# A change to a kernel

A Trainium2 kernel in raw Bass. Each change is traced through the code before it is run; then its result is given, and at the end why.

## The inputs

From the reference program:

~~~python
D_MODEL = 1024
BATCH = 1
SEQ = 256
DEPTH = 4
N_MIXERS = 3
MEM_LEN = 256
BLOCK = 128
ROPE_THETA = 10000.0
NEG = -1e30
LN_EPS = 1e-5
RMS_EPS = 1e-6
A_HEADS = 16
A_KV_HEADS = 4
A_HEAD_DIM = 64
A_WINDOW = 128
LRU_WIDTH = D_MODEL
LRU_BLOCKS = 4
LRU_BLOCK_W = LRU_WIDTH // LRU_BLOCKS
LRU_CONV = 4
LRU_C = 8.0
C_HEADS = 8
C_NOPE = 128
C_ROPE = 64
C_V = 128
C_Q_RANK = 384
C_KV_RANK = 256
X_HEADS = 4
X_HEAD_DIM = D_MODEL // X_HEADS
D_FF = 2816
FFN_CONV = 3
ALPHA = (2.0 * DEPTH) ** 0.25
BETA = (8.0 * DEPTH) ** -0.25
N_A = (DEPTH + 2) // 3
N_B = (DEPTH + 1) // 3
N_C = DEPTH // 3
DEPTH_2 = 2
HEAD_DIM = 64
N_HEADS_TOTAL = D_MODEL // HEAD_DIM
N_MEM_HEADS = 4
N_MIX_HEADS = N_HEADS_TOTAL - N_MEM_HEADS
D_MIX = N_MIX_HEADS * HEAD_DIM
D_MEMQ = N_MEM_HEADS * HEAD_DIM
MEM_TOKENS = 256
CONV_WIDTH = 3
Q_BLOCK = 128
DILATED_BRANCHES = ((128, 1), (512, 4), (2048, 16))
N_MIXERS_2 = 2
N_A_LAYERS = (DEPTH_2 + 1) // 2
N_B_LAYERS = DEPTH_2 // 2
NORM_EPS = 1e-6
def setup_inputs(seed=0):
    out = dict(first_inputs(seed))
    for name, value in second_inputs(seed + 1).items():
        if name != "x":
            out[name + "_2"] = value
    return out
def setup_inputs(seed=0):
    import zlib
    import numpy as np
    out = dict(_drawn_inputs(seed))
    spreads = {}
    factors = {'a_sinks': 4.158,
     'b_conv_b': 6.776,
     'b_b_rgate': 8.0,
     'b_b_igate': 8.0,
     'c_q_norm': 8.0,
     'c_kv_norm': 8.0,
     'f_conv_b': 8.0,
     'norm_mem_2': 4.576,
     'conv_b_2': 2.719}
    for name, (base, spread) in spreads.items():
        noise = np.random.default_rng([zlib.crc32(name.encode()), seed]).standard_normal(out[name].shape)
        drawn = base * np.exp(spread * noise) if base else spread * noise
        out[name] = __import__('jax').numpy.asarray(drawn.astype(out[name].dtype))
    for name, factor in factors.items():
        out[name] = (out[name] * factor).astype(out[name].dtype)
    return out
~~~

## The kernel

This version passes the check below. Parts that the changes do not touch are left out, as marked.

~~~python
from contextlib import ExitStack
import concourse.bass as bass
from concourse import mybir
F32 = mybir.dt.float32
F32R = mybir.dt.float32r
ACT = mybir.ActivationFunctionType
ALU = mybir.AluOpType
AX = mybir.AxisListType.X
P = 128
SEQ = 256
TB = SEQ // P
D = 1024
KT = D // P
# ... lines 14 to 18 left out
FF = 2816
FT = FF // P
TAPS = 3
A_HEADS, A_KV, HD = 16, 4, 64
C_HEADS, C_NOPE, C_ROPE, C_V, C_QR, C_KVR = 8, 128, 64, 128, 384, 256
X_HEADS, X_HD = 4, 256
LRU_TAPS, LRU_C = 4, 8.0
# ... lines 26 to 30 left out
RING = 8
AHEAD = 4
BANK = 512
SIGNALS = (
# ... lines 35 to 48 left out
    "base",
# ... lines 50 to 72 left out
class Memory:
    def __init__(self, nc, ctx, t):
        sbuf = lambda name, shape, dt=F32: ctx.enter_context(nc.sbuf_tensor(name, shape, dt))
        self.raw = sbuf("w_raw", [P, RAW, UNIT])
        self.hi = sbuf("w_hi", [P, RING, UNIT], F32R)
        self.lo = sbuf("w_lo", [P, RING, UNIT], F32R)
        self.psum = ctx.enter_context(nc.psum_tensor("psum", [P, 8, BANK], F32))
# ... lines 80 to 92 left out
        self.qt = sbuf("qt", [P, KT, SEQ])
# ... lines 94 to 106 left out
    def parameters(self, t, sbuf):
        tile = lambda ap: ap.rearrange("t (m p) -> (t m) p", p=P)
        vec = lambda ap: ap.rearrange("(m p) -> m p", p=P)
        batches, self.col = [], {}
        half = (TAPS + 1) * 2 * FT // 2
        for name, w, b, depth in (("f", t["f_conv_w"], t["f_conv_b"], DEPTH),
                                  ("g", t["conv_w_2"], t["conv_b_2"], DEPTH_2)):
            for l in range(depth):
                taps = tile(w[l])
                batches.append(((name, l), [taps[0:half]]))
                batches.append((None, [taps[half:TAPS * 2 * FT], vec(b[l])]))
# ... lines 118 to 122 left out
        for j, (name, parts) in enumerate(batches):
            if name is not None:
                self.col[name] = at
# ... lines 126 to 131 left out
    def cols(self, name, off, n=1):
        a = self.col[name] + off
# ... lines 134 to 149 left out
def down_tiles(q):
    return {2: (), 3: (0, 1), FT: (FT - 2, FT - 1)}.get(q, (q - 2,))
class Attention:
    def __init__(self, heads, per, tiles, mask, scale, sink=False, decay=False):
        self.heads, self.per, self.tiles = heads, per, tiles
        self.mask, self.scale, self.sink, self.decay = mask, scale, sink, decay
# ... lines 156 to 191 left out
class Engine:
    def __init__(self, nc, m, s, t, counts):
# ... lines 194 to 196 left out
        self.unit = 0
        self.limit = None
        self.tag = self.x = self.h = "start"
    def up(self, ins, name, *which):
        ins.then_inc(self.s[name], 1)
        n = self.made[name] = self.made.get(name, 0) + 1
        self.counts[(name, *which)] = (name, n)
        return n
# ... lines 205 to 210 left out
    def wait_ge(self, *which):
        if self.dry:
            return
        name, n = self.counts[which]
        if n > self.passed.get(name, 0):
            self.passed[name] = n
            self.eng.wait_ge(self.s[name], n)
# ... lines 218 to 394 left out
class Sync(Engine):
    def unit_in(self, src):
        u = self.unit
# ... lines 398 to 411 left out
        self.unit += 1
# ... lines 413 to 421 left out
        self.eng = self.nc.sync
# ... lines 423 to 477 left out
    def out_finish(self, part, scale, key):
# ... lines 479 to 508 left out
    def feed_forward(self, params, silu_half, memory):
        name, l = params
        w = self.t["f_w_up" if name == "f" else "w_up_2"][l]
        up = rows(w)
# ... lines 513 to 516 left out
        for m in range(2, FT + 1):
            if m < FT:
                for half in range(2):
                    c = (half * FT + m) * P
# ... lines 521 to 528 left out
class Tensor(Engine):
    def start(self):
        self.eng = self.nc.tensor
# ... lines 532 to 537 left out
    def take(self, k, n):
        self.wait_ge("w_lo", self.unit)
        s = self.unit % RING
        self.unit += 1
# ... lines 542 to 547 left out
        self.eng.matmul(out, stat[0], mov[0], start=first, stop=False)
        self.eng.matmul(out, stat[0], mov[1], start=False, stop=False)
        return self.eng.matmul(out, stat[1], mov[0], start=False, stop=last)
# ... lines 551 to 556 left out
    def feature_out(self, out, unit, operand=None):
        hi, lo = unit
# ... lines 559 to 566 left out
        units = [self.take(KT, P) for _ in ks]
# ... lines 568 to 581 left out
    def project_tokens(self, what, ks, n, by="kept", part=None):
# ... lines 583 to 587 left out
        for u in range(first, last):
            unit = self.take(kn, n)
            for b in range(TB):
                ins = self.token_products(ks[b], n, b, u, unit)
# ... lines 592 to 595 left out
    def token_products(self, k, n, b, u, unit):
        hi, lo = unit
# ... lines 598 to 603 left out
    def project_blocks(self, what, ks, n, by="kept"):
        units = []
# ... lines 606 to 614 left out
        for u, unit in enumerate(units):
            ins = self.token_products(ks[1], n, 1, u, unit)
# ... lines 617 to 681 left out
    def sliding_start(self, j):
        m = self.m
        kw = A_KV * HD
        half = lambda h: lambda b, i: m.tok[:, b, h * BANK + i * P:h * BANK + (i + 1) * P]
        self.project_blocks("q0", (6, 7), BANK, "rotated")
        self.project_tokens("k", (4, 5), kw, "rotated")
        self.turn_tokens("q0", half(1), 4, (0, 1))
        self.project_tokens("v", (6, 7), kw, part=(0, 1))
        self.turn_tokens("k", half(0), A_KV, (2, 3))
# ... lines 691 to 694 left out
        def score(h, b, out):
            return self.eng.matmul(out, m.qt[:, h // 2, b * P:(b + 1) * P],
# ... lines 697 to 741 left out
    def latent_start(self):
# ... lines 743 to 747 left out
        for u in range(KT // 2):
            if u == 3:
                self.turn_latent()
            unit = self.take(2, C_QR)
            for b in range(TB):
                ins = self.token_products(ks[b], C_QR, b, u, unit)
# ... lines 754 to 776 left out
        def score(h, b, out):
            tb, n = slice(b * P, (b + 1) * P), out.shape[1]
            self.eng.matmul(out, m.qt[:, h, tb], m.kt[:, h, 0:n], start=True, stop=False)
# ... lines 780 to 824 left out
    def cross_start(self, l):
# ... lines 826 to 829 left out
        def score(h, b, out):
            for q in range(per):
                ins = self.eng.matmul(out, m.qt[:, per * h + q, b * P:(b + 1) * P], m.mem_kt[:, per * h + q, :],
# ... lines 833 to 923 left out
    def out_finish(self, part, scale, key):
        for b in range(TB):
            self.claim(b + 2)
        units = []
# ... lines 928 to 948 left out
    def sums_to(self, part, scale, key):
# ... lines 950 to 955 left out
    def feed_forward(self, params, silu_half, memory):
        m = self.m
        def up_half(q, half):
            k = TILE_BANKS[q % 4]
            if half == 0:
                self.claim(k)
            self.used(self.feature_out(m.pair(k)[:, half, :], self.take(KT, P)), "made", self.tag, q)
            self.free[k] = ("conv", self.tag, q)
        def turned_tile(q):
            k = TILE_BANKS[q % 4]
            self.claim(k)
            for half in range(2):
                for b in range(TB):
                    self.wait_ge("kept", self.tag, "first", b)
                    c = (2 * half + q) * P
                    ins = self.eng.transpose(m.pair(k)[:, half, b * P:(b + 1) * P], m.n_tok[:, b, c:c + P],
# ... lines 972 to 974 left out
        def down_part(q, unit, b, c, first, last):
            cs, tb = slice(c * BANK, (c + 1) * BANK), slice(b * P, (b + 1) * P)
            stat = [x[:, q % 2, tb] for x in m.hid]
            for x, y in ((0, 0), (0, 1), (1, 0)):
                ins = self.eng.matmul(m.psum[:, b + 2 * c, :], stat[x], unit[y][:, 0, cs],
# ... lines 980 to 986 left out
        for q in range(3, FT):
            for half in range(2):
                up_half(q, half)
            for r in down_tiles(q):
                unit = self.take(1, D)
                self.wait_ge("hid", self.tag, r)
                for b in range(TB):
                    for c in range(2):
                        if r == 0:
                            self.claim(b + 2 * c)
                        ins = down_part(r, unit, b, c, r == 0, False)
                self.used(ins, "down", self.tag, r)
        units = [self.take(1, D) for _ in range(2)]
        for b in range(TB):
            for c in range(2):
                for q in (FT - 2, FT - 1):
                    self.wait_ge("hid", self.tag, q)
                    ins = down_part(q, units[q - FT + 2], b, c, False, q == FT - 1)
# ... lines 1005 to 1014 left out
    def forgetting_start(self):
# ... lines 1016 to 1039 left out
        def score(h, b, out):
            self.eng.matmul(out, m.qt[:, h // 2, b * P:(b + 1) * P], m.mixer_keys(h)[:, 0:out.shape[1]],
# ... lines 1042 to 1058 left out
    def dilated_start(self):
# ... lines 1060 to 1068 left out
        def score(h, b, out):
            return self.eng.matmul(out, m.qt[:, h // 2, b * P:(b + 1) * P], m.mixer_keys(h)[:, 0:out.shape[1]],
# ... lines 1071 to 1082 left out
class Splitter(Engine):
    total = 0
    split_next = 0
    def units(self, n=1):
        for _ in range(n):
            self.unit += 1
            last = min(self.unit - 1 + AHEAD, self.total - 1)
            if self.limit is not None:
                last = min(last, self.limit)
            while self.split_next <= last:
                self.split(self.split_next)
                self.split_next += 1
    def units_of(self, n):
        self.units(KT // (2 if n > 256 else 4 if n > P else KT))
class Scalar(Splitter):
    def split(self, u):
        s = u % RING
        slot, n = self.counts.get(("w_landed", u), (u % RAW, 0))
        self.eng.wait_ge(self.s.landed[slot], n)
        if u >= RING:
            self.wait_ge("w_used", u - RING)
        self.up(self.eng.copy(self.m.hi[:, s, :], self.m.raw[:, u % RAW, :]), "w_hi", u)
    def keep(self, copies, *which, scale=None):
        for dst, src in copies:
            if scale is None:
                ins = self.eng.copy(dst, src)
            else:
                ins = self.eng.activation(dst, src, ACT.Copy, scale=scale)
# ... lines 1111 to 1116 left out
    def project_features(self, what, tiles, dst, scale=None):
        m = self.m
        self.units(2)
        for a, k in enumerate((4, 5)):
            self.wait_ge("made", self.tag, what, a)
            self.keep(self.copies(dst, m.psum[:, k:k + 1, 0:SEQ], a, 1), what, a, scale=scale)
        for j in range(2, tiles, 2):
            self.units(2)
            self.wait_ge("made", self.tag, what, j)
            self.keep(self.copies(dst, m.pair(4 + (j // 2 + 1) % 4), j, 2), what, j, scale=scale)
# ... lines 1127 to 1151 left out
    def turn_tokens(self, what, dst, tiles, ks, scale=None):
        for j in range(0, tiles, 2):
            nt = min(2, tiles - j)
            self.wait_ge("turned", self.tag, what, j)
            self.keep(self.copies(dst, self.m.pair(ks[j // 2])[:, 0:nt, :], j, nt), what + "_t", j, scale=scale)
    def start(self):
        self.eng = self.nc.scalar
# ... lines 1159 to 1172 left out
    def sliding_start(self, j):
# ... lines 1174 to 1177 left out
        self.turn_tokens("q0", m.qt[:, 0:4, :], 4, (0, 1), SLIDING.scale)
# ... lines 1179 to 1183 left out
    def keep_query_half(self):
        self.turn_tokens("q1", self.m.qt[:, 4:8, :], 4, (0, 1), SLIDING.scale)
    def recurrent_block(self):
# ... lines 1187 to 1189 left out
        gate, u = m.qt, m.kt
# ... lines 1191 to 1196 left out
        self.up(self.eng.activation(ab, ab, ACT.Exp, scale=-1.0), "act", self.tag, "lam_exp")
        def conv_tiles(blk):
            for i in (2 * blk, 2 * blk + 1):
                self.units()
                self.wait_ge("made", self.tag, "u", i)
                self.up(self.eng.activation(u[:, i, :], m.psum[:, 4 + i % 2, 0:SEQ], ACT.Identity,
                                            scale=lru((LRU_TAPS - 1) * KT + i), bias=lru(conv_b + i)),
                        "base", self.tag, i)
        def sigmoids(blk):
            for q, (dst, bias) in enumerate(((r, b_r), (ig, b_i))):
                self.units()
                self.wait_ge("made", self.tag, "sig", blk, q)
                for a in range(2):
                    jt = 2 * blk + a
                    ins = self.eng.activation(dst[:, jt, :], m.pair(6 + q)[:, a, :], ACT.Sigmoid,
                                              bias=lru(bias + jt))
                self.up(ins, "kept", self.tag, "sig", blk, q)
        def decays(q):
# ... lines 1215 to 1217 left out
            for j in range(h.start, h.stop):
                ins = self.eng.activation(th[:, j, :], r[:, j, :], ACT.Tanh, scale=pos[:, j:j + 1])
            self.up(ins, "act", self.tag, "tanh", q)
            self.wait_ge("act", self.tag, "tanh", q)
            for j in range(h.start, h.stop):
                ins = self.eng.activation(r[:, j, :], r[:, j, :], ACT.Exp, scale=neg[:, j:j + 1])
# ... lines 1224 to 1252 left out
    def rms(self, what, src, width, col):
        squares = self.m.e[:].rearrange("p a b n -> p (a b n)")
        for b in range(TB):
            ins = self.eng.activation(squares[:, b * D:b * D + width], src(b), ACT.Square, scale=width ** -0.5,
                                      accum_out=self.m.norm[:, col + b:col + b + 1])
        self.up(ins, "squared", self.tag, what)
    def latent_start(self):
        m = self.m
        c_kv = C_KVR + C_ROPE
        lat = lambda c0, n: (lambda b: m.tok[:, b, c0:c0 + n])
        self.project_tokens("ckv", (6, 7), c_kv, lat(C_QR, c_kv))
        self.wait_ge("kept", self.tag, "ckv", 1)
        self.rms("ckv", lat(C_QR, C_KVR), C_KVR, 12)
        self.units(3)
        self.split_banks("ckv", m.hid, 2)
        self.wait_ge("vec", self.tag, "zeroed")
        self.wait_ge("turned", self.tag, "kr", 0)
        self.keep(self.copies(lambda i: m.krt[:, i, :], m.psum[:, 5:6, 0:SEQ], 0, 1), "kr_t", 0)
        self.units(1)
        self.wait_ge("made", self.tag, "cq")
        for b in range(TB):
            self.keep([(m.tok[:, b, 0:C_QR], m.psum[:, 2 + b, 0:C_QR])], "cq", b)
        self.wait_ge("kept", self.tag, "cq", 1)
        self.wait_ge("squared", self.tag, "ckv")
        self.rms("cq", lat(0, C_QR), C_QR, 8)
        for g in range(2):
            self.latent_keys(g)
            self.keep_latent_keys(g)
        self.split_banks("cq", m.xt, 3)
        self.units(2)
        for g in range(2):
            self.latent_query(g)
            self.keep_latent_query(g)
        self.turn_tokens("qr", m.qrt, C_HEADS // 2, (0, 1), LATENT.scale)
    def latent_keys(self, g):
        self.units()
    latent_query = latent_keys
    def keep_latent_keys(self, g):
        m = self.m
        ks = (2, 3) if g == 1 else (0, 1)
        self.wait_ge("made", self.tag, "k", g)
        self.keep([(m.kt[:, 2 * g:2 * g + 2, :], m.pair(ks[0]))], "k", g)
        self.wait_ge("made", self.tag, "v", g)
        self.keep([(m.v[:, :, g * 2 * C_V:(g + 1) * 2 * C_V], m.pair(ks[1]))], "v", g)
    def keep_latent_query(self, g):
        self.wait_ge("made", self.tag, "q", g)
        self.keep([(self.m.qt[:, 2 * g:2 * g + 2, :], self.m.pair(4 + g))], "q", g, scale=LATENT.scale)
    def cross_start(self, l):
        self.keep_first()
    def cross_query(self, j, a):
        self.units()
    def keep_cross_queries(self):
        for j in range(2):
            self.keep_cross_query(j)
    def keep_cross_query(self, j):
        self.wait_ge("made", self.tag, "q", j)
        self.keep([(self.m.qt[:, 2 * j:2 * j + 2, :], self.m.pair((4, 6, 0, 1)[j]))], "q", j)
    def output(self, group):
        self.wait_ge("valued", self.tag, group.g)
        src = self.m.pair(group.value_bank())[:, 0:group.of.tiles, :]
        self.up(self.eng.copy(self.m.xt[0][:, group.ts, :], src), "x_hi", self.tag, "out", group.tile0)
    def exponentials(self, group):
        m, a, s = self.m, group.of, group.g % 2
        keys = KEYS[a.mask]
        nm, sm = (m.stat[:, s, q, 0:a.per * TB] for q in (1, 2))
        self.wait_ge("shift", self.tag, group.g)
        if a.sink:
            es = m.small[:, s, 0:a.per * TB]
            self.eng.activation(es, es, ACT.Exp)
        for i in range(a.per):
            src = m.e[:, s, i, :] if a.mask else m.psum[:, group.score_bank(i), :]
            for b in range(TB):
                ins = self.eng.activation(
                    m.e[:, s, i, keys[b]], src[:, keys[b]], ACT.Exp,
                    bias=nm[:, TB * i + b:TB * i + b + 1], scale=1.0 if a.mask else a.scale,
                    accum_out=sm[:, TB * i + b:TB * i + b + 1])
        self.up(ins, "exps", self.tag, group.g)
    def probabilities(self, group):
        m, s, width = self.m, group.g % 2, WIDTH[group.of.mask]
        for i, h in enumerate(group.heads):
            self.wait_ge("probs_turned", self.tag, h)
            if self.pt_read[s] is not None:
                self.wait_ge(*self.pt_read[s])
            self.up(self.eng.copy(m.pt[:, s, i, 0:width], m.psum[:, group.turn_bank(i), 0:width]),
                    "probs", self.tag, h)
        self.pt_read[s] = ("valued", self.tag, group.g)
    def sum_unit(self, j, bs=(0, 1)):
        if 0 in bs:
# ... lines 1341 to 1349 stand in the diff
        part(1, 1)
        self.split_half(key, 0, 1)
        for h in range(2):
            self.split_half(key, 1, h)
    def squares(self, b, c):
        m = self.m
        self.wait_ge("added", self.tag, b, c)
        self.up(self.eng.activation(m.e[:, b, c, :], m.x_tok[:, b, c * BANK:(c + 1) * BANK], ACT.Square,
                                    scale=D ** -0.5, accum_out=m.norm[:, 16 + 2 * b + c:17 + 2 * b + c]),
                "squared", self.tag, "x", b, c)
    add_part = squares
    def last_squares(self, b):
        m = self.m
        self.wait_ge("normed", self.tag, "norm", b, 1)
        for c in range(2):
            ins = self.eng.activation(m.e[:, b, c, :], m.x_tok[:, b, c * BANK:(c + 1) * BANK], ACT.Square,
                                      scale=D ** -0.5, accum_out=m.norm[:, 16 + 2 * b + c:17 + 2 * b + c])
        self.up(ins, "squared", self.tag, "x", b, 1)
    def norm_finish_last(self):
        for b in range(TB):
            self.last_squares(b)
    def feed_forward(self, params, silu_half, memory):
        m = self.m
        col = lambda o: m.par[:, m.col[params] + o:m.col[params] + o + 1]
        def tile(q):
            s = q % 2
            out = [m.pair(TILE_BANKS[q % 4])[:, half, :] for half in range(2)]
# ... lines 1377 to 1387 stand in the diff
            self.wait_ge("prod", self.tag, q)
            if q >= 2:
                self.wait_ge("down", self.tag, q - 2)
            self.up(self.eng.copy(m.hid[0][:, s, :], m.kt[:, 2 + s, :]), "hid_hi", self.tag, q)
        self.keep_first()
# ... lines 1393 to 1403 stand in the diff
            for c in range(2):
                part(b, c)
        if key is not None:
            self.split_turned(key)
    def second_memory_norm(self, l):
        self.wait_ge("mem2_in", self.tag)
        self.rms("mem", lambda b: self.m.tok[:, b, :], D, 12)
    def second_memory_features(self):
        self.split_turned((self.tag, "mem"))
    def second_memory(self, l):
        m = self.m
        self.wait_ge("vec", "mem_zeroed")
        self.project_features("k", D_MEMQ // P, lambda i: m.mem_kt[:, i, :])
        self.project_tokens("mv", (6, 7), D_MEMQ, lambda b: m.mem_v[:, b, 0:D_MEMQ])
    def forgetting_start(self):
        m = self.m
        ab = m.small[:, 1, :]
        self.units_of(MIX_HEADS)
        self.wait_ge("vec", self.tag, "f_abs")
        self.up(self.eng.activation(ab, ab, ACT.Exp, scale=-1.0), "act", self.tag, "f_exp")
        self.project_tokens("v0", (6, 7), BANK, lambda b: m.v[:, b, 0:BANK])
        self.project_tokens("v1", (2, 3), D_MIX - BANK, lambda b: m.v[:, b, BANK:D_MIX])
        self.memory_queries()
        self.keep_memory_queries()
        self.wait_ge("vec", self.tag, "zeroed")
        for g in range(3):
            self.forgetting_tiles(g)
            self.keep_forgetting_tiles(g)
        self.turn_tokens("c", m.krt, 1, (7,))
    def forgetting_tiles(self, g):
        self.units(2)
    def keep_forgetting_tiles(self, g):
        m = self.m
        src = m.pair((1, 4, 5, 0, 1, 0)[g])
        self.wait_ge("made", self.tag, "qk", g)
        self.eng.activation(m.qt[:, g, :], src[:, 0, :], ACT.Copy, scale=HD ** -0.5)
        self.keep([(m.mixer_keys(2 * g + h)[h * HD:(h + 1) * HD, :], src[h * HD:(h + 1) * HD, 1, :])
                   for h in range(2)], "qk", g)
    def dilated_start(self):
        m = self.m
        self.units_of(BANK)
        self.units_of(BANK)
        self.wait_ge("vec", self.tag, "zeroed")
        self.turn_tokens("q0", m.qt[:, 0:4, :], 4, (0, 1), DILATED.scale)
        self.project_tokens("v0", (4, 5), BANK, lambda b: m.v[:, b, 0:BANK])
        self.turn_tokens("k0", m.mixer_keys, 4, (2, 3))
        self.project_tokens("v1", (6, 7), D_MIX - BANK, lambda b: m.v[:, b, BANK:D_MIX])
    def late_queries(self):
        self.units_of(D_MIX - BANK)
    late_keys = late_queries
    def keep_late_queries(self):
        self.turn_tokens("q1", self.m.qt[:, 4:6, :], 2, (0,), DILATED.scale)
    def keep_late_keys(self):
        self.turn_tokens("k1", lambda i: self.m.mixer_keys(8 + i), 2, (1,))
    def memory_queries(self):
        self.units(2)
    def keep_memory_queries(self):
        self.wait_ge("made", self.tag, "qm", 0)
        self.keep([(self.m.qrt[:, 0:2, :], self.m.pair(0))], "qm", 0)
class Vector(Splitter):
    fill_first = Engine.nothing
    def fill_last(self, fill, c):
        fill(self, c)
    def split(self, u):
        s = u % RING
        self.wait_ge("w_hi", u)
        self.up(self.eng.tensor_tensor(self.m.lo[:, s, :], self.m.raw[:, u % RAW, :],
                                       self.m.hi[:, s, :].bitcast(F32), ALU.subtract), "w_lo", u)
    def step(self, ins, *which):
        return self.up(ins, "vec", *which)
    def after(self, n):
        if n > self.passed.get("vec", 0):
            self.passed["vec"] = n
            self.eng.wait_ge(self.s["vec"], n)
    def low(self, dst, src, hi, tag, what, j, nt):
        self.wait_ge("x_hi", tag, what, j)
        n = self.up(self.eng.tensor_tensor(dst, src, hi.bitcast(F32), ALU.subtract), "ready", (tag, what), j)
        for a in range(nt):
            self.call("ready", n, "ready", (tag, what), j + a)
            for b in range(TB):
# ... lines 1484 to 1505 left out
        self.eng = self.nc.vector
# ... lines 1507 to 1514 left out
    def zero_padding(self, tiles, *which):
        for half in range(2):
            ins = self.eng.memset(tiles[(1 - half) * HD:(2 - half) * HD, half:tiles.shape[1]:2, :], 0.0)
# ... lines 1518 to 1528 left out
    def rotated_tokens(self, what, ks, n, half):
        for b, k in enumerate(ks):
            self.rotated_block(what, k, n, half, b)
    def rotated_block(self, what, k, n, half, b):
        dst = self.m.tok[:, b, half * BANK:half * BANK + n].rearrange("p (h d) -> p h d", d=HD)
# ... lines 1534 to 1562 left out
    def recurrent_block(self):
        m = self.m
        lru = lambda off, n=1: m.cols("lru", off, n)
        gate, u = m.qt, m.kt
# ... lines 1567 to 1579 left out
        def conv_tiles(blk):
            for i in (2 * blk, 2 * blk + 1):
                self.units()
                out = m.psum[:, 4 + i % 2, 0:SEQ]
                self.wait_ge("base", self.tag, i)
# ... lines 1585 to 1641 left out
    def rms(self, what, src, dst, col, gain):
        for b in range(TB):
            self.wait_ge("rstd", self.tag, what)
            n = self.up(self.eng.scalar_tensor_tensor(dst(b), src(b), self.m.norm[:, col + 2 + b:col + 3 + b], gain,
# ... lines 1646 to 1664 left out
        self.units(2)
        self.split_banks("cq", m.xt, 3)
        for g in range(2):
            self.units()
            self.wait_ge("made", self.tag, "qr", g)
            for b in range(TB):
                dst = m.tok[:, b, g * SEQ:(g + 1) * SEQ].rearrange("p (h d) -> p h d", h=4)
                self.up(self.rope(m.pair(6 + g)[:, b, :], 4, b, dst), "rotated", self.tag, "qr", g)
                self.wait_ge("rotated", self.tag, "qr", g)
        self.call("rotated", self.made["rotated"], "rotated", self.tag, "qr")
        self.units(2)
    def latent_keys(self, g):
        self.units()
    latent_query = latent_keys
    def cross_start(self, l):
        self.units(KT // 2)
    def cross_query(self, j, a):
        self.units()
    def output(self, group):
        hi, lo = self.m.xt
        self.low(lo[:, group.ts, :], self.m.pair(group.value_bank())[:, 0:group.of.tiles, :], hi[:, group.ts, :],
                 self.tag, "out", group.tile0, group.of.tiles)
    def shift(self, group):
        m, a, s = self.m, group.of, group.g % 2
        keys = KEYS[a.mask]
        n = a.per * TB
        mx, nm = (m.stat[:, s, q, 0:n] for q in (0, 1))
        sink = m.qrt[:, 0, group.g * n:(group.g + 1) * n]
        csum = m.norm[:, 8:8 + 2 * MIX_HEADS]
        if a.mask:
            self.wait_ge("mask_in", self.tag)
        if self.e_read[s] is not None:
            self.wait_ge(*self.e_read[s])
        for i, h in enumerate(group.heads):
            src, e = m.psum[:, group.score_bank(i), :], m.e[:, s, i, :]
            self.wait_ge("scored", self.tag, h)
            if a.decay:
                for b in range(TB):
                    ins = self.eng.scalar_tensor_tensor(
                        e[:, keys[b]], src[:, keys[b]], csum[:, b * MIX_HEADS + h:b * MIX_HEADS + h + 1],
                        m.mask[:, keys[b]], ALU.add, ALU.add)
                self.up(ins, "masked", self.tag, h)
                self.wait_ge("masked", self.tag, h)
                for b in range(TB):
                    ins = self.eng.tensor_reduce(mx[:, TB * i + b:TB * i + b + 1], e[:, keys[b]], AX, ALU.max)
            elif a.mask:
                for b in range(TB):
                    ins = self.eng.tensor_tensor_reduce(
                        e[:, keys[b]], src[:, keys[b]], m.mask[:, keys[b]], 1.0, LEAST, ALU.add, ALU.max,
                        mx[:, TB * i + b:TB * i + b + 1])
                self.up(ins, "masked", self.tag, h)
            else:
                ins = self.eng.tensor_reduce(mx[:, TB * i:TB * i + TB],
                                             src.rearrange("p (b n) -> p b n", b=TB), AX, ALU.max)
        if a.mask and not a.decay:
            self.wait_ge("masked", self.tag, group.heads[-1])
        else:
            self.after(self.step(ins))
        if a.sink:
            self.after(self.step(self.eng.tensor_tensor(mx, mx, sink, ALU.max)))
        ins = self.eng.tensor_scalar(nm, mx, -(1.0 if a.mask else a.scale), None, ALU.mult)
        if a.sink:
            self.after(self.step(ins))
            ins = self.eng.tensor_tensor(m.small[:, s, 0:n], nm, sink, ALU.add)
        self.up(ins, "shift", self.tag, group.g)
    def normalise(self, group):
        m, a, s = self.m, group.of, group.g % 2
        sm, rs = (m.stat[:, s, q, 0:a.per * TB] for q in (2, 3))
        self.wait_ge("exps", self.tag, group.g)
        if a.sink:
            self.after(self.step(self.eng.tensor_tensor(sm, sm, m.small[:, s, 0:a.per * TB], ALU.add)))
        self.after(self.step(self.eng.reciprocal(rs, sm)))
        for i, h in enumerate(group.heads):
            for b in range(TB):
                e = m.e[:, s, i, KEYS[a.mask][b]]
                ins = self.eng.tensor_scalar(e, e, rs[:, TB * i + b:TB * i + b + 1], None, ALU.mult)
            self.up(ins, "normed_e", self.tag, h)
        self.e_read[s] = ("probs_turned", self.tag, group.heads[-1])
    def sum_unit(self, j, bs=(0, 1)):
        if 0 in bs:
# ... lines 1745 to 1753 stand in the diff
        self.split_half(key, 0, 0)
        part(1, 1)
        self.split_half(key, 0, 1)
        scale(1)
        for h in range(2):
            self.split_half(key, 1, h)
    def sums_to(self, part, scale, key):
        for c in range(2):
            part(0, c)
        scale(0)
        if key is not None:
            self.split_half(key, 0, 0)
        for c in range(2):
            part(1, c)
        if key is not None:
            self.split_half(key, 0, 1)
        scale(1)
        if key is not None:
            for h in range(2):
                self.split_half(key, 1, h)
    def norm_part(self, b, c):
        m = self.m
        cs = slice(c * BANK, (c + 1) * BANK)
        z = m.n_tok[:, b, :]
        stats = m.small[:, 2:4, 0:12]
        self.wait_ge("summed", self.tag, b, c)
        self.up(self.eng.scalar_tensor_tensor(z[:, cs], m.x_tok[:, b, cs], ALPHA, m.psum[:, b + 2 * c, :],
                                              ALU.mult, ALU.add), "added", self.tag, b, c)
        self.wait_ge("added", self.tag, b, c)
        n = self.step(self.eng.bn_stats(stats[:, b, 6 * c:6 * c + 6], z[:, cs]))
        if c == 1:
            self.after(n)
            self.after(self.step(self.eng.bn_aggr(m.norm[:, 2 * b:2 * b + 2], stats[:, b, :])))
            var = m.norm[:, 2 * b + 1:2 * b + 2]
            self.up(self.eng.tensor_scalar(var, var, LN_EPS, None, ALU.add), "var", self.tag, b)
    def norm_scale(self, b):
        m = self.m
        mean, r = m.norm[:, 2 * b:2 * b + 1], m.norm[:, 4 + b:5 + b]
        self.wait_ge("var", self.tag, b)
        self.wait_ge("rows_in", self.tag)
        for c in range(2):
            cs = slice(c * BANK, (c + 1) * BANK)
            z, x = m.n_tok[:, b, cs], m.x_tok[:, b, cs]
            n = self.step(self.eng.scalar_tensor_tensor(z, z, mean, m.gain_row[:, cs], ALU.subtract, ALU.mult))
            self.wait_ge("rstd", self.tag, b)
            self.after(n)
            self.up(self.eng.scalar_tensor_tensor(x, z, r, m.bias_row[:, cs], ALU.mult, ALU.add),
                    "normed", self.tag, "norm", b, c)
    def norm_finish_last(self):
        self.add_scale(0)
        self.add_scale(1)
    def add_scale(self, b):
        self.rms_factor(b)
        self.rms_apply(b)
    def rms_factor(self, b):
        m = self.m
        part = [m.norm[:, 16 + 2 * b + c:17 + 2 * b + c] for c in range(2)]
        self.wait_ge("squared", self.tag, "x", b, 1)
        self.up(self.eng.scalar_tensor_tensor(part[0], part[0], RMS_EPS, part[1], ALU.add, ALU.add),
                "var", self.tag, "x", b)
        self.factor = self.tag
    def rms_apply(self, b):
        m = self.m
        self.wait_ge("rstd", self.factor, "x", b)
        self.wait_ge("rows_in", self.factor, "x")
        row = {"ffn3": m.third_row, "second0": m.gain_row, "gated0": m.third_row, "second1": m.gain_row,
               "gated1": m.bias_row}[self.factor]
        for c in range(2):
            cs = slice(c * BANK, (c + 1) * BANK)
            self.up(self.eng.scalar_tensor_tensor(m.n_tok[:, b, cs], m.x_tok[:, b, cs], m.norm[:, 20 + b:21 + b],
                                                  row[:, cs], ALU.mult, ALU.mult),
                    "normed", self.factor, "applied", b, c)
    def add_part(self, b, c):
        m = self.m
        h = m.x_tok[:, b, c * BANK:(c + 1) * BANK]
        self.wait_ge("summed", self.tag, b, c)
        self.up(self.eng.tensor_tensor(h, h, m.psum[:, b + 2 * c, :], ALU.add), "added", self.tag, b, c)
    def feed_forward(self, params, silu_half, memory):
        m = self.m
        col = lambda o: m.par[:, m.col[params] + o:m.col[params] + o + 1]
# ... lines 1834 to 1846 stand in the diff
                    if d < TAPS - 1:
                        first.append(self.step(ins))
                    else:
                        self.up(ins, "gate_conv" if half == silu_half else "conv", self.tag, q)
            self.wait_ge("silu", self.tag, q)
            self.wait_ge("conv", self.tag, q)
            self.up(self.eng.tensor_tensor(m.kt[:, 2 + s, :], m.kt[:, s, :], m.qt[:, 2 * s + 1 - silu_half, :],
                                           ALU.mult), "prod", self.tag, q)
            self.wait_ge("hid_hi", self.tag, q)
            self.up(self.eng.tensor_tensor(m.hid[1][:, s, :], m.kt[:, 2 + s, :], m.hid[0][:, s, :].bitcast(F32),
                                           ALU.subtract), "hid", self.tag, q)
        self.units(KT // 2)
# ... lines 1859 to 1869 stand in the diff
        self.wait_ge("rows_in", self.tag, "mem")
        self.rms("mem", tok, tok, 12, (self.m.third_row, self.m.bias_row)[l][:])
        if l == 0:
            self.zero_padding(self.m.mem_kt, "mem_zeroed")
    def second_memory_features(self):
        self.split_turned((self.tag, "mem"))
    def second_memory(self, l):
        self.units(D_MEMQ // P)
        self.units_of(D_MEMQ)
    def forgetting_start(self):
        m = self.m
        H = MIX_HEADS
        z, ab, s, w8, neg, lf = (m.small[:, q, :] for q in (0, 1, 2, 3, 5, 6))
        self.zero_padding(m.kt, self.tag, "zeroed")
        self.units_of(H)
        self.wait_ge("small_in", self.tag)
        self.wait_ge("made", self.tag, "f")
        for b in range(TB):
            self.up(self.eng.tensor_tensor(z[:, b * H:(b + 1) * H], m.psum[:, 4 + b, 0:H], m.small[:, 4, 0:H], ALU.add),
                    "masked", self.tag, "f", b)
        self.wait_ge("masked", self.tag, "f", 1)
        self.step(self.eng.scalar_tensor_tensor(ab, z, -1.0, z, ALU.mult, ALU.max), self.tag, "f_abs")
        self.step(self.eng.tensor_scalar(neg, z, 0.0, None, ALU.min))
        self.units(1)
        self.wait_ge("act", self.tag, "f_exp")
        self.after(self.log1p(ab, s, w8))
        self.step(self.eng.tensor_tensor(lf, neg, s, ALU.subtract), self.tag, "log_f")
        self.units(3)
        self.units_of(D_MIX - BANK)
        self.units(2 + 4)
        csum, neg_c = m.norm[:, 8:8 + 2 * H], m.tok[:, :, 0:P]
        self.step(self.eng.memset(neg_c, 0.0))
        self.wait_ge("made", self.tag, "sums")
        self.after(self.step(self.eng.tensor_copy(csum, m.psum[:, 6, 0:2 * H]), self.tag, "sums"))
        for b in range(TB):
            self.up(self.eng.tensor_scalar(neg_c[:, b, 0:H], csum[:, b * H:(b + 1) * H], -1.0, None, ALU.mult),
                    "rotated", self.tag, "c")
        self.units(2)
    def forgetting_tiles(self, g):
        self.units(2)
    def dilated_start(self):
        self.zero_padding(self.m.kt, self.tag, "zeroed")
        self.units_of(BANK)
        self.rotated_tokens("q0", (4, 5), BANK, 0)
        self.units_of(BANK)
        self.rotated_tokens("k0", (6, 7), BANK, 1)
        self.units_of(BANK)
        self.units_of(D_MIX - BANK)
    def late_queries(self):
        self.units_of(D_MIX - BANK)
        self.wait_ge("turned", self.tag, "q0", 2)
        self.rotated_tokens("q1", (0, 1), D_MIX - BANK, 0)
    def late_keys(self):
        self.units_of(D_MIX - BANK)
        self.wait_ge("turned", self.tag, "k0", 2)
        self.rotated_tokens("k1", (6, 7), D_MIX - BANK, 1)
    def memory_queries(self):
        self.units(2)
class Pool(Engine):
    def load(self, dst, src, name, *which):
        with self.nc.allow_non_contiguous_dma(reason="small parameter"):
            ins = self.eng.dma_start(dst, src)
        self.landing(ins, name, *which)
    def start(self):
        m, t = self.m, self.t
        self.eng = self.nc.gpsimd
        self.before, self.mask_read = ("x_in",), None
        self.up(self.eng.memset(m.neg_half[:], -0.5), "pool", "neg_half")
        self.wait_ge("pool", "neg_half")
        for dst, src in ((m.ident[:], t["c_ident"]), (m.rope_cos[:], rows(t["c_cos"])),
                         (m.rope_sin[:], rows(t["c_sin"]))):
            self.load(dst, src, "const_in")
        self.wait_ge("mem_in")
        for dst, src in m.par_loads:
            self.load(dst, src, "par_in")
        self.load(m.x_tok[:], rows(t["x"]), "x_in")
    def power(self, r, mean, *which):
        self.up(self.eng.tensor_tensor(r, mean, self.m.neg_half[:, 0:r.shape[1]], ALU.pow), "rstd", *which)
    def power_of_squares(self, r, mean, *which):
        self.wait_ge("squared", *which)
# ... lines 1950 to 1978 left out
    def sums_to(self, part, scale, key):
# ... lines 1980 to 2016 left out
    def feed_forward(self, params, silu_half, memory):
# ... lines 2018 to 2042 left out
def write(nc, m, s, t, counts, total):
# ... lines 2044 to 2047 left out
    return engines[0].unit
# ... lines 2049 to 2098 left out
~~~

## The check

Each version is built for the chip and then run in the instruction-level simulator with its race detector on. The run must end, and the outputs must be finite and agree with the reference within bounds. A version can fail by a data race, a semaphore race, a deadlock, NaN or inf, wrong values, a read of memory that it has not written, or a refusal by the build. The simulator fills memory that was never written with NaN and refuses most reads of bytes that still belong to an earlier tile.

## Change 1, to the kernel above

~~~diff
--- before.py
+++ after.py
@@ -1341,9 +1341,10 @@
             self.units()
     def out_finish(self, part, scale, key):
         self.limit = self.unit + RING - 1
+        self.units(KT // 4)
         for b in range(TB):
             part(b, 0)
-        self.units(KT // 2)
+        self.units(KT // 4)
         self.limit = None
         part(0, 1)
         self.split_half(key, 0, 0)
@@ -1377,11 +1378,10 @@
             self.wait_ge("made", self.tag, q)
             if q >= 2:
                 self.wait_ge("prod", self.tag, q - 2)
-            for half in range(2):
-                ins = self.eng.activation(m.qt[:, 2 * s + half, :], out[half], ACT.Identity,
-                                          scale=col((TAPS - 1) * 2 * FT + half * FT + q),
-                                          bias=col(TAPS * 2 * FT + half * FT + q))
-            self.up(ins, "base", self.tag, q)
+            for half in (silu_half, 1 - silu_half):
+                self.up(self.eng.activation(m.qt[:, 2 * s + half, :], out[half], ACT.Identity,
+                                            scale=col((TAPS - 1) * 2 * FT + half * FT + q),
+                                            bias=col(TAPS * 2 * FT + half * FT + q)), "base", self.tag, q, half)
             self.wait_ge("gate_conv", self.tag, q)
             self.up(self.eng.activation(m.kt[:, s, :], m.qt[:, 2 * s + silu_half, :], ACT.Silu),
                     "silu", self.tag, q)
@@ -1393,11 +1393,13 @@
         for q in range(FT):
             if q >= 2:
                 self.units(2 + len(down_tiles(q)))
+            if q == FT - 1:
+                self.limit = self.unit + RING - 1
+                self.units()
             tile(q)
             if q == MEMORY_TILE and memory is not None:
                 self.second_memory_norm(memory)
-        self.limit = self.unit + RING - 1
-        self.units(2)
+        self.units()
         self.limit = None
     def sums_to(self, part, scale, key):
         for b in range(TB):
@@ -1745,9 +1747,10 @@
             self.units()
     def out_finish(self, part, scale, key):
         self.limit = self.unit + RING - 1
+        self.units(KT // 4)
         for b in range(TB):
             part(b, 0)
-        self.units(KT // 2)
+        self.units(KT // 4)
         self.limit = None
         part(0, 1)
         scale(0)
@@ -1834,13 +1837,13 @@
         def tile(q):
             s = q % 2
             out = [m.pair(TILE_BANKS[q % 4])[:, half, :] for half in range(2)]
-            self.wait_ge("base", self.tag, q)
             first = []
             for d in range(1, TAPS):
                 for half in (silu_half, 1 - silu_half):
                     cv = m.qt[:, 2 * s + half, :]
                     if d > 1:
                         self.after(first.pop(0))
+                    self.wait_ge("base", self.tag, q, half)
                     ins = self.eng.scalar_tensor_tensor(
                         cv[:, d:SEQ], out[half][:, 0:SEQ - d], col((TAPS - 1 - d) * 2 * FT + half * FT + q),
                         cv[:, d:SEQ], ALU.mult, ALU.add)
@@ -1859,11 +1862,13 @@
         for q in range(FT):
             if q >= 2:
                 self.units(2 + len(down_tiles(q)))
+            if q == FT - 1:
+                self.limit = self.unit + RING - 1
+                self.units()
             tile(q)
             if q == MEMORY_TILE and memory is not None:
                 self.second_memory_norm(memory)
-        self.limit = self.unit + RING - 1
-        self.units(2)
+        self.units()
         self.limit = None
     def second_memory_norm(self, l):
         tok = lambda b: self.m.tok[:, b, :]
~~~

### Trace

**1. Hunks in order.**
- Scalar and Vector `out_finish` (two hunks): `self.units(KT // 2)`, 4 units after both `part(b, 0)`, becomes `KT // 4` = 2 before and 2 after. Touches the hi/lo ring, "w_hi", "w_lo", "w_used".
- Scalar `tile(q)`: the two Identity activations into `m.qt[:, 2*s+half, :]` now run in the order `silu_half`, `1 - silu_half`. Each raises "base" under the key `(tag, q, half)`, so two increments per tile replace one.
- Scalar and Vector `feed_forward` tails (two hunks): `limit` is set and one unit is taken before `tile(FT-1)`, the other after it.
- Vector `tile(q)`: the single wait on `("base", tag, q)` becomes a wait per half, directly before each `scalar_tensor_tensor`.

**2. `out_finish` units.** Let u0 be `self.unit` on entry, so `limit` = u0+7. `units` splits up to `self.unit - 1 + AHEAD`. The new first pair raises the unit to u0+2 and splits through u0+5; the later pair reaches u0+7. The old code reached u0+7 in one go. Splitting u0+4 and u0+5 waits on "w_used" of u0-4 and u0-3. Could those need `part(b, 0)` first? They belong to units taken before this method, while `part(b, 0)` consumes "summed" on Vector, or "added" on Scalar. The Tensor lines that mark these units used are left out. The printed start of Tensor's method claims banks 2 and 3, which come after those units' takes. Nothing printed makes units u0-4 and u0-3 depend on `part`. Scalar and Vector make the same move, so the order w_hi before w_lo is kept. No cycle appears.

**3. Tail of `feed_forward`.** FT = 22. At q = 21, `down_tiles(21)` = (19,), so 3 units are taken first. Let u0 be the unit after them. Then u0-3 and u0-2 are the up halves of tile 21, u0-1 is down 19, u0-4 is down 18, and u0 and u0+1 are the last two downs. The limit is u0+7, as before. The early `units()` splits u0+4, needing `w_used` of u0-4, down 18. Tensor runs that at its q = 20 trip, after "hid" 18, and tile 18 was emitted on both engines three tiles earlier. So splitting before tile 21 does not wait on tile 21. The last `units()` splits u0+5 and needs u0-3, an up half of tile 21. Its bank comes from `TILE_BANKS[1]`, freed by "conv" of tile 17. That closes too, and the total of two units is unchanged.

**4. "base" counts and names.** At q = 0 the activations give n = 1 for `silu_half` and 2 for the other. At q = 10 they give 21 and 22, and at q = 21, 43 and 44, plus any offset from earlier uses. `up` stores `(name, tag, q, half)`, and Vector waits on exactly that key. The same `silu_half` argument reaches both engines. At d = 2 the waits are already passed, so they emit nothing. Recurrent `conv_tiles` keeps its own three-part key. Tensor's and Pool's partly hidden `feed_forward` bodies cannot be checked for an old key. All increments come from Scalar in order, so no wait can be met by the wrong half.

**5. SBUF data in the tile.** Does Vector touch a `qt` row that Scalar is still writing? For `silu_half` = 0, s = 0: Scalar finishes row 0 and raises n = 1; Vector then updates row 0 while Scalar writes row 1. These are different rows. Vector touches row 1 only after n = 2. The d = 2 pass waits `self.after(first.pop(0))`. Reuse of the rows at q+2 is held by Scalar's wait on "prod" q-2. The data itself stays ordered.

**6. PSUM banks in the tile.** Both halves come from `out = [m.pair(TILE_BANKS[q % 4])[:, half, :] for half in range(2)]`. The definition of `pair` is left out, but its uses show the layout: the psum tensor is `[P, 8, BANK]` with BANK = 512 fp32, and Tensor's `up_half` claims one k for both halves, writes `m.pair(k)[:, half, :]` of 256 columns each, and frees `self.free[k]` under one key. Two halves of 256 fp32 fill exactly one 2 KiB bank. So both halves of tile q lie in bank k, across all 128 partitions.

Trip q = 0, `silu_half` = 0. Scalar: activation A reads bank k columns 0–255 and raises base = 1; activation B, next on its queue with no wait between, reads bank k columns 256–511 and raises base = 2. Vector: waits base ≥ 1, then its d = 1 operation reads `out[0][:, 0:255]`, columns 0–254 of the same bank.

What orders Vector's read against B? Vector has only seen base = 1, which is A's completion. Scalar's next wait is "gate_conv", placed after B. Nothing orders the two. B is queued directly behind A and streams 256 elements at 1.2 GHz, roughly 213 ns plus fixed latency, so an overlap is the expected schedule. Trip q = 10 repeats it with base 21, and q = 21 with 43.

**7. Is read against read harmless?** The columns differ and both are reads, so byte-wise there is no conflict. The Trainium skill's PSUM page says otherwise for banks: two engines on one bank × quadrant at the same time raise `PSUM_COLLISION`, with ScalarE-read against VectorE-read and disjoint columns included, and colliding reads mostly return wrong data. It asks for semaphore guards by bank × quadrant, not by address.

The removed `self.wait_ge("base", self.tag, q)` was that guard: the single increment came after both activations, so Scalar had left the bank before Vector entered. Its replacement guards only one half.

**8. Later users of the bank.** Could Tensor add a second conflict? The bank is freed under `("conv", tag, q)`, raised by Vector's last d = 2 operation, after base for both halves has been seen. Scalar's "silu" and "hid_hi" read SBUF only. The next tile's matmuls therefore start clean.

**9. Operands.** The activations and `scalar_tensor_tensor` keep their shapes, with one PSUM tensor input each. No new operand form appears.

**10. Weighing.** The unit moves and the limit close on the printed lines. The split "base" leaves Scalar's second Identity and Vector's first tap unordered on one PSUM bank, on every tile of every feed-forward layer. The forecast is a PSUM bank conflict reported as a race. The remaining doubt is whether the check flags two reads of one bank; if it does not, the values are right and the version would pass.

Verdict before the run: it fails with a data race (chance of passing: 30 in 100).

### Result

The version failed with a data race.

~~~text
PsumBankConflict: PSUM bank conflict (core 0): DVE READ(psum) and the earlier Activation READ(psum) both use PSUM bank 4, partitions 0-31, and nothing orders them: the earlier instruction is Activation instruction #202 and engine DVE is only synchronized with Activation instructions through #201.
Prior Instruction I-16148 : ACT Activation out=[dt.float32@qt_set+256:[[2048, 128], [1, 256]]] in=[dt.float32@psum_set+2304:[[4096, 128], [1, 256]], dt.float32@par_set+154:[[1120, 128], [1, 1]], dt.float32@par_set+110:[[1120, 128], [1, 1]], 0] func=ActivationFunctionType.Identity  update:S[base]++1
Current Instruction I-19816 : DVE TensorScalarPtr wait:S[base]>=1 out=[dt.float32@qt_set+1:[[2048, 128], [1, 255]]] in=[dt.float32@psum_set+2048:[[4096, 128], [1, 255]], dt.float32@par_set+44:[[1120, 128], [1, 1]], dt.float32@qt_set+1:[[2048, 128], [1, 255]]] op0=AluOpType.mult reverse0=False op1=AluOpType.add reverse1=False apply_transpose=False is_tensor_scalar_addr=False is_scalar_tensor_tensor=True is_tensor_tensor_scan=False negate_second_output=False  update:S[vec]++1
~~~

## Trying a fix

Step 6 found this: I-16148 is activation B at q = 0, reading bank 4 (2304 = 2048 + 256) as Activation #202; I-19816 is Vector's first tap at 2048, whose `S[base]>=1` covers only #201. Vector's wait must count B.

~~~diff
--- before.py
+++ after.py
@@ -1844,5 +1844,5 @@
                     if d > 1:
                         self.after(first.pop(0))
-                    self.wait_ge("base", self.tag, q, half)
+                    self.wait_ge("base", self.tag, q, 1 - silu_half)
                     ins = self.eng.scalar_tensor_tensor(
                         cv[:, d:SEQ], out[half][:, 0:SEQ - d], col((TAPS - 1 - d) * 2 * FT + half * FT + q),
~~~

`1 - silu_half` is raised last, so Vector's first tap waits for count 2 at q = 0 and 44 at q = 21, after both bank reads; later taps emit no further wait. The activation order, the split increments and the unit moves stay. Scalar reaches both increments without waiting on this tile's taps, so no cycle is added. The remaining risk is a hidden ring wait in `out_finish` or the feed-forward tail. Chance of passing: 84 in 100.

The patched version passed the check.

The run confirms the cure in the simulator; the patched version was not run on a chip. The forecast's "later taps emit no further wait" holds for "base" alone: `self.after(first.pop(0))` still waits. Vector gives up starting its first tap beside Scalar's second Identity, and the first increment gains nothing. One `self.up` after both activations would serve too.

## Why change 1 failed

The deciding rule, in the message and on the Trainium skill's PSUM page, is that two engines on one bank and quadrant must be ordered, even for reads of disjoint columns. The original single "base" increment after both activations, with one wait before Vector's loop, supplied that order. On a chip, overlapping reads raise `PSUM_COLLISION` and mostly return wrong data; whether these two overlap there was not tried.

The trace in hindsight. The forecast of a data race was right. Step 6 decided it, and step 7 supplied the rule that reads in disjoint columns still conflict. Both hold.

Step 10's doubt whether two reads of one bank are flagged is settled: they are. The patched version keeps the `out_finish` and tail moves of steps 2 and 3, and they pass the check with it. Steps 2 and 3 rested partly on left-out Tensor lines, among them those that raise "w_used", and step 4 on the partly hidden Pool and Tensor bodies. Step 6 inferred the layout of `pair`, which the message's offsets confirm.

To carry over. When one completion count is split into finer ones so that a second engine can start earlier, check whether the pieces share a PSUM bank and quadrant. Accesses to it by two engines, even reads of disjoint columns, still need an order between them.
